# A change to a kernel

A Trainium2 kernel in raw Bass. Each change is traced through the code before it is run; then its result is given, and at the end why.

## The inputs

From the reference program:

~~~python
D_MODEL = 2048
BATCH = 1
SEQ = 256
DEPTH = 2
CTX_LEN = 256
GRID_W = 64
D_MIX = D_MODEL
HEAD_DIM = 128
ATTN_W = D_MIX // 2
N_HEADS = ATTN_W // HEAD_DIM
N_KV_HEADS = 2
GQA_GROUP = N_HEADS // N_KV_HEADS
KV_W = N_KV_HEADS * HEAD_DIM
POOL_W = D_MIX // 4
POOL_WINDOWS = (2, 4, 8, 16)
POOL_GROUPS = len(POOL_WINDOWS)
POOL_GC = POOL_W // POOL_GROUPS
FOURIER_W = D_MIX - ATTN_W - POOL_W
FOURIER_GROUPS = 4
FOURIER_GC = FOURIER_W // FOURIER_GROUPS
OFF_Q = 0
OFF_K = OFF_Q + ATTN_W
OFF_V = OFF_K + KV_W
OFF_POOL = OFF_V + KV_W
OFF_FOURIER = OFF_POOL + POOL_W
OFF_GATE = OFF_FOURIER + FOURIER_W
IN_W = OFF_GATE + D_MIX
Q_BLOCK = 128
ROPE_THETA = 10000.0
AXIS_ROT = HEAD_DIM // 2
EPS = 1e-6
CHUNK = 64
N_EVEN = (DEPTH + 1) // 2
N_ODD = DEPTH // 2
ROPE_THETA_2 = 500000.0
NORM_EPS = 1e-5
A_HEADS = 8
A_HEAD_DIM = 128
A_ROPE_DIM = A_HEAD_DIM // 4
A_NOPE_DIM = A_HEAD_DIM - A_ROPE_DIM
A_V_DIM = 128
A_WIDTH = A_HEADS * A_V_DIM
A_Q_RANK = 512
A_KV_RANK = 256
def setup_inputs(seed=0):
    out = dict(first_inputs(seed))
    for name, value in second_inputs(seed + 1).items():
        if name != "x":
            out[name + "_2"] = value
    return out
def setup_inputs(seed=0):
    import zlib
    import numpy as np
    out = dict(_drawn_inputs(seed))
    spreads = {}
    factors = {'ctx': 2.764,
     'ada_b': 3.637,
     'norm_g': 4.535,
     'q_norm_g': 8.0,
     'k_norm_g': 8.0,
     'pool_scale': 6.022,
     'norm_xattn_2': 8.0,
     'norm_mem_2': 8.0,
     'final_norm_2': 8.079,
     'dsa_cq_norm_2': 3.866,
     'dsa_ckv_norm_2': 8.0,
     'dsa_kidx_norm_2': 3.577,
     'rwkv_w2_2': 3.572,
     'rwkv_a0_2': 3.548,
     'rwkv_k_k_2': 8.0,
     'rwkv_k_a_2': 6.28,
     'rwkv_ln_w_2': 6.966,
     'rwkv_ln_b_2': 7.308,
     's5_lam_re_2': 64.0,
     's5_lam_im_2': 22.056,
     's5_log_dt_2': 25.08,
     's5_b_re_2': 30.808,
     's5_b_im_2': 31.312,
     's5_c_re_2': 30.896,
     's5_c_im_2': 30.944,
     's5_b_glu_2': 39.678,
     'norm_ffn_2': 4.637}
    for name, (base, spread) in spreads.items():
        noise = np.random.default_rng([zlib.crc32(name.encode()), seed]).standard_normal(out[name].shape)
        drawn = base * np.exp(spread * noise) if base else spread * noise
        out[name] = jnp.asarray(drawn.astype(out[name].dtype))
    for name, factor in factors.items():
        out[name] = (out[name] * factor).astype(out[name].dtype)
    return out
~~~

## The kernel

This version passes the check below. Parts that the changes do not touch are left out, as marked.

~~~python
import numpy as np
import concourse.bass as bass
from concourse import mybir
from contextlib import ExitStack
F = mybir.dt.float32
FR = mybir.dt.float32r
I32 = mybir.dt.int32
ACT = mybir.ActivationFunctionType
ALU = mybir.AluOpType
AX = mybir.AxisListType
P = 128
RING = 3
# ... lines 13 to 17 left out
        self.sem, self.n, self.at = sem, 0, {}
    def up(self, key=None, by=1):
        self.n += by
        if key is not None:
            self.at[key] = self.n
        return self.sem, by
    def of(self, key):
        return self.sem, self.at.get(key, 1)
# ... lines 26 to 29 left out
        self.do, self.met = do, {}
    def wait_ge(self, sem, value):
        if value > self.met.get(sem.name, 0):
            self.met[sem.name] = value
            self.do.wait_ge(sem, value)
class Count:
    def matmul(self, *a, **k):
        return self
# ... lines 38 to 40 left out
class Banks:
    def __init__(self, banks):
        self.banks, self.i, self.free = banks, 0, [None] * len(banks)
    def take(self, sig, key):
        j = self.i % len(self.banks)
        self.i += 1
        was, self.free[j] = self.free[j], (sig, key)
        return self.banks[j], (was[0].of(was[1]) if was else (sig.sem, 0))
    def part(self, a, b):
        p = Banks(self.banks[a:b])
        p.free = self.free[a:b]
        return p
# ... lines 53 to 58 left out
def r3(ap, k):
    return ap.rearrange("p (k t) -> p k t", k=k)
class K:
    def __init__(self, nc, ctx, D, at, cat):
# ... lines 63 to 66 left out
        self.act, self.dve, self.gps = sem("act_result"), sem("dve_result"), sem("pool_result")
# ... lines 68 to 73 left out
        self.ps = [ctx.enter_context(nc.psum_tensor(f"ps{i}", [P, 512], F)) for i in range(8)]
# ... lines 75 to 92 left out
        self.sq = [self.scr[:, 1024:2048], self.scr[:, 3072:4096]]
# ... lines 94 to 96 left out
        self.at, self.cat = at, cat
# ... lines 98 to 111 left out
        self.bank = {}
# ... lines 113 to 116 left out
        self.slabs, self.piece, self.raw, self.first, self.out_by = [], [], {}, {}, []
# ... lines 118 to 268 left out
def pe_tile(K, p, op, opkey, freed, side=None, every=4, order=None):
# ... lines 270 to 316 left out
def act_part(K, op, opkey, k, src):
    K.a.do.activation(part(op, 0, k, src), src, ACT.Copy).then_inc(*K.act.up((*opkey, k)))
def dve_part(K, op, opkey, k, src):
    K.v.wait_ge(*K.act.of((*opkey, k)))
    K.v.do.tensor_tensor(part(op, 1, k, src), src, part(op, 0, k, src).bitcast(F), ALU.subtract).then_inc(*K.dve.up((*opkey, k)))
def pe_norm(K, key, kt):
    pe = K.pe
    b, was = K.xb.take(K.act, (*key, "std"))
    K.bank[key] = b
    pe.wait_ge(*was)
    for k in range(kt):
        pe.wait_ge(*(K.dve if k % 2 else K.act).of((*key, "sq", k)))
        t = pe.do.matmul(b[:, 0:256], K.ones, K.sq[k // 4 % 2][:, k % 4 * 256:k % 4 * 256 + 256], start=k == 0, stop=k == kt - 1)
        if k % 4 == 3 or k == kt - 1:
            t.then_inc(*K.prod.up((*key, "sq", k // 4)))
def act_norm_sum(K, key, src, kt, D, eps):
    a = K.a
    for k in range(0, kt, 2):
        if k >= 8:
            a.wait_ge(*K.prod.of((*key, "sq", k // 4 - 2)))
        a.do.activation(K.sq[k // 4 % 2][:, k % 4 * 256:k % 4 * 256 + 256], src(k), ACT.Square).then_inc(*K.act.up((*key, "sq", k)))
    a.wait_ge(*K.prod.of((*key, "sq", (kt - 1) // 4)))
    a.do.activation(K.rstd, K.bank[key][:, 0:256], ACT.Sqrt, bias=K.eps[eps], scale=1.0 / D).then_inc(*K.act.up((*key, "std")))
def dve_norm_sum(K, key, src, kt):
    v = K.v
    for k in range(1, kt, 2):
        if k >= 8:
            v.wait_ge(*K.prod.of((*key, "sq", k // 4 - 2)))
        v.do.tensor_tensor(K.sq[k // 4 % 2][:, k % 4 * 256:k % 4 * 256 + 256], src(k), src(k), ALU.mult).then_inc(*K.dve.up((*key, "sq", k)))
# ... lines 346 to 362 left out
def dve_shifted(K, op, opkey, k, y, shift):
    K.v.wait_ge(*K.act.of((*opkey, k)))
    K.v.do.scalar_tensor_tensor(out=half(op, 1, k), in0=y, scalar=shift(k), in1=half(op, 0, k).bitcast(F), op0=ALU.add,
                                op1=ALU.subtract).then_inc(*K.dve.up((*opkey, k)))
# ... lines 367 to 370 left out
        v.do.scalar_tensor_tensor(out=dst(k), in0=src(k), scalar=gain(k), in1=K.rstd, op0=ALU.mult,
                                  op1=ALU.mult).then_inc(*K.dve.up((*key, "y", k)))
def adder(K, key):
    return K.gps if key in (("nf", 0), ("nf", 1)) else K.dve
def act_square(K, key, k, src, z=0, gain=1.0):
# ... lines 376 to 378 left out
    a.do.activation(K.sqr[z][k % 2] if k else K.acc[z], src, ACT.Square, scale=gain).then_inc(*K.act.up((*key, "sq", k)))
def dve_square(K, key, k, z=0):
    v = K.v
    if k:
        v.wait_ge(*K.act.of((*key, "sq", k)))
# ... lines 384 to 386 left out
def pool_square(K, key, k):
    g = K.g
    g.wait_ge(*K.act.of((*key, "sq", k)))
    if k > 1:
        g.wait_ge(*K.gps.of((*key, "acc", k - 1)))
    g.do.tensor_tensor(K.acc[0], K.acc[0], K.sqr[0][k % 2], ALU.add).then_inc(*K.gps.up((*key, "acc", k)))
def pe_total(K, key, z=0):
    pe = K.pe
    b, was = K.xb.take(K.act, (*key, "std"))
    K.bank[key] = b
# ... lines 397 to 410 left out
    K.a.do.activation(half(op, 0, k), src, ACT.Identity, scale=gain).then_inc(*K.act.up((*opkey, k)))
def dve_scaled(K, op, opkey, k, src, gain):
    K.v.wait_ge(*K.act.of((*opkey, k)))
    K.v.do.scalar_tensor_tensor(out=half(op, 1, k), in0=src, scalar=gain, in1=half(op, 0, k).bitcast(F), op0=ALU.mult,
                                op1=ALU.subtract).then_inc(*K.dve.up((*opkey, k)))
# ... lines 416 to 445 left out
def act_turn(K, h, n, qt):
# ... lines 447 to 450 left out
    a.do.activation(h.pt(n)[:, 0:j, qt * P:(qt + 1) * P], r3(K.bank[h.key("pt", n, qt)][:, 0:h.nk], j),
                    ACT.Copy).then_inc(*K.act.up(h.key("ptc", n, qt)))
# ... lines 453 to 463 left out
def dve_max(K, h, n, qt, mask=None):
# ... lines 465 to 478 left out
def act_exp(K, h, n, qt, masked=False):
# ... lines 480 to 487 left out
    a.do.activation(h.p(n, qt), x, ACT.Exp, bias=st[:, 1:2], scale=SC, accum_out=st[:, 2:3]).then_inc(*K.act.up(h.key("ex", n, qt)))
# ... lines 489 to 498 left out
    K.X = r3(K.place("x1", K.low, 8192), 16)
    K.M = r3(K.place("m", o, 4096), 16)
    K.cst = K.place("const1", o + 4096, 1920)
    o += 4096 + 1920
    con = lambda n: K.cst[:, K.cat[n][0]:K.cat[n][0] + K.cat[n][1]]
    K.cos1, K.sin1, K.perm1, K.csc = con("cos1"), con("sin1"), con("perm1"), con("csc")
    K.cn, K.snneg = r3(con("cn"), 2), r3(con("snneg"), 2)
    ada = K.place("ada", o + 4736, 304)
    K.ada = [ada[:, 96 * i:96 * i + 96].rearrange("p (k s) -> p k s", s=2) for i in range(2)]
    K.sil = ada[:, 0:16]
    K.gsc = ada[:, 192:224].rearrange("p (k s) -> p k s", s=2)
    K.sc, K.sel = ada[:, 224:286], ada[:, 288:290]
    K.fgn = K.sil
    K.KT = r3(K.place("kt", o, 1024), 2)
    K.VT = K.place("vt", o + 1024, 1024).rearrange("p (t d) -> p t d", t=4)
    z = K.place("z", o + 2048, 1920)
    K.qb = [z[:, 256 * i:256 * i + 256] for i in range(3)]
    K.zb = [z[:, 640 * i:640 * i + 640] for i in range(3)]
    K.fw = K.place("fw", o + 3968, 512)
    K.r2 = K.place("r2", o + 4480, 256)
    scr = K.scr
    K.tq = scr[:, 0:256]
    K.tsq = [scr[:, 256:512], scr[:, 512:768]]
    K.row = scr[:, 768:1024]
    K.fb = [scr[:, 1024 + 256 * i:1280 + 256 * i] for i in range(4)]
    K.sg = [scr[:, 3072:3328], scr[:, 3328:3584]]
    K.ub = [scr[:, 2048 + 512 * i:2560 + 512 * i] for i in range(4)]
    K.vb = [scr[:, 1024:1280], scr[:, 1280:1536]]
# ... lines 527 to 570 left out
    K.bank[key] = b
# ... lines 572 to 592 left out
        K.turning = None
# ... lines 594 to 597 left out
        K.turning = K.fills[K.fill[p]]
def before(l, c):
    return (l, c - 1) if c else (0, 23) if l else None
def act_row(K, l, c):
# ... lines 602 to 605 left out
    a.do.activation(K.row, K.bank["ada", l, c][:, 0:256], ACT.Copy).then_inc(*K.act.up(("row", l, c)))
# ... lines 607 to 633 left out
def act_norm1_parts(K, l, s):
# ... lines 635 to 639 left out
    for k in range(16):
        a.wait_ge(*K.dve.of(("n1", l, s, "y", k)))
        a.do.activation(half(K.opa, 0, k), K.M[:, k, :], ACT.Identity, bias=sh(k)).then_inc(*K.act.up(("h", l, s, k)))
# ... lines 643 to 657 left out
        v.do.scalar_tensor_tensor(out=K.M[:, k, :], in0=x_at(K, s)(k), scalar=K.gsc[:, k, s:s + 1], in1=K.rstd, op0=ALU.mult,
                                  op1=ALU.mult).then_inc(*K.dve.up(("n1", l, s, "y", k)))
# ... lines 660 to 779 left out
def act_gates(K, l, s):
    a, p = K.a, K.first["gate", l, s]
    act_feed(K, p)
    for n in range(16):
# ... lines 784 to 787 left out
        a.do.activation(K.sg[n % 2], K.M[:, n, :], ACT.Sigmoid).then_inc(*K.act.up(("gate", l, s, n)))
# ... lines 789 to 800 left out
def act_small(K, what, l, s, n):
# ... lines 802 to 806 left out
    a.do.activation(u[:, 0:w], K.bank[(what + "1", *t)][:, 0:w], ACT.Copy).then_inc(*K.act.up((what + "1", *t)))
# ... lines 808 to 812 left out
    a.do.activation(K.fb[2 + n % 2], K.bank[(what + "2", *t)][:, 0:256], ACT.Copy).then_inc(*K.act.up((what + "2", *t)))
def dve_gates(K, l, s):
    v, p = K.v, K.first["gate", l, s]
    dve_feed(K, p)
    for n in range(16):
        dve_feed(K, ahead(K, p + n))
        dve_sum(K, p + n, K.M[:, n, :]).then_inc(*K.dve.up(("gsum", l, s, n)))
        v.wait_ge(*K.act.of(("gate", l, s, n)))
        v.do.tensor_tensor(K.M[:, n, :], K.M[:, n, :], K.sg[n % 2], ALU.mult).then_inc(*K.dve.up(("gate", l, s, n)))
# ... lines 822 to 837 left out
def dve_small(K, what, l, s, n):
# ... lines 839 to 842 left out
    if what == "pool":
        v.do.scalar_tensor_tensor(out=m, in0=b, scalar=K.col(f"ps{l}", n), in1=m, op0=ALU.mult, op1=ALU.mult).then_inc(*K.dve.up(("pool3", *t)))
# ... lines 845 to 877 left out
    v.do.scalar_tensor_tensor(out=buf, in0=buf, scalar=gain, in1=K.r2, op0=ALU.mult, op1=ALU.mult).then_inc(*K.dve.up(("hnorm", *t, n)))
def dve_rotate(K, t, n, buf):
# ... lines 880 to 885 left out
    v.do.tensor_tensor(buf, buf, K.tq, ALU.add).then_inc(*K.dve.up(("rot", *t, n)))
# ... lines 887 to 940 left out
def act_vturn(K, l, s, n):
    K.a.wait_ge(*K.prod.of(("vv", l, s, n)))
    K.a.do.activation(K.VT[:, 2 * s:2 * s + 2, P * n:P * n + P], r3(K.bank["vv", l, s, n][:, 0:256], 2),
                      ACT.Copy).then_inc(*K.act.up(("vv", l, s, n)))
# ... lines 945 to 996 left out
def pe_heads(K, l, s, h, i):
# ... lines 998 to 1008 left out
    if 0 <= i - 3 < 8:
        n = i - 3
        for qt in range(2):
# ... lines 1012 to 1014 left out
            pe.wait_ge(*K.dve.of((("hnorm" if s else "rot"), *t, n)))
# ... lines 1016 to 1049 left out
def dve_queries(K, l, s):
    v, t, h = K.v, ("q", l, s), heads1(K, l, s)
    for i in range(13):
# ... lines 1053 to 1058 left out
        for k in mix_ready(l, i) if i > 10 else []:
            dve_part(K, K.opa, ("mix", l, s), k, K.M[:, k, :])
        if 0 <= i - 5 < 8:
            n = i - 5
            v.wait_ge(*K.prod.of(h.key("pv", n)))
            v.do.tensor_tensor(K.M[:, n, :], K.bank[h.key("pv", n)][:, 0:256], K.M[:, n, :], ALU.mult).then_inc(*K.dve.up(h.key("out", n)))
        if 0 <= i - 3 < 8:
            for qt in range(2):
                dve_max(K, h, i - 3, qt)
            for k in mix_ready(l, i):
                dve_part(K, K.opa, ("mix", l, s), k, K.M[:, k, :])
# ... lines 1070 to 1092 left out
def act_wout(K, l, s):
# ... lines 1094 to 1096 left out
    else:
        a.wait_ge(*K.dve.of(("att", l, s, "out", 7)))
        a.do.activation(K.sqr[0][0], K.M[:, 0, :], ACT.Copy).then_inc(*K.act.up("mix0"))
        for k in range(15, -1, -1):
# ... lines 1101 to 1104 left out
            act_part(K, K.opb, ("mix", l, s), k, K.M[:, k, :] if k else K.sqr[0][0])
# ... lines 1106 to 1110 left out
def dve_wout(K, l, s):
    v, p = K.v, K.first["wout", l, s]
    v.wait_ge(*K.dve.of(("att", l, s, "out", 7)))
    if l == 0:
        dve_part(K, K.opa, ("mix", l, s), 7, K.M[:, 7, :])
    else:
        for k in range(15, -1, -1):
            dve_part(K, K.opb, ("mix", l, s), k, K.M[:, k, :] if k else K.sqr[0][0])
# ... lines 1119 to 1121 left out
    elif l:
# ... lines 1123 to 1142 left out
        K.turning = (0, c)
# ... lines 1144 to 1193 left out
def places2(K):
    K.x = r3(K.place("x2", K.low, 4096), 16)
    K.mixw = K.place("mix", K.low + 4096, 4096)
    K.mix = r3(K.mixw, 16)
    o = K.rest
    K.opb = K.place("opb", o, 8192, FR)
    ev = K.place("even", o, 8960)
    K.R, K.KK, K.VV = (r3(ev[:, 2048 * i:2048 * i + 2048], 8) for i in range(3))
    K.LO = r3(ev[:, 6144:6912], 3)
    K.cq, K.ckv, K.kid, K.kro = r3(ev[:, 6912:7936], 4), r3(ev[:, 7936:8448], 2), ev[:, 8448:8704], ev[:, 8704:8960]
    K.spare = ev[:, 6912:8960]
    K.rr, K.omu = K.scr[:, 3072:3328], K.scr[:, 3328:3355]
    K.ht = [K.scr[:, 0:256], K.scr[:, 256:512]]
    q = 12288
    d = K.place("dsa", q + 8192, 7168)
    K.wk = d[:, 0:1024]
    K.ckvT = r3(d[:, 3072:3584], 2)
    K.q8, K.qi = r3(d[:, 1024:3072], 8), r3(d[:, 3584:5632], 8)
    K.SC, K.NEG = r3(d[:, 5632:6144], 2), r3(d[:, 6144:6656], 2)
    K.rot = [d[:, 6656 + 256 * i:6912 + 256 * i] for i in range(2)]
    dc, e = K.mixw[:, 2048:2820], K.scr
    K.dc, K.tab = dc, K.mixw[:, 2820:3844].rearrange("p (a b t) -> p a b t", a=2, b=2)
    K.permA, K.permI, K.inv, K.allow = dc[:, 0:P], dc[:, P:256], dc[:, 256:260], r3(dc[:, 260:772], 2)
    K.an, K.turns, K.iota = (e[:, 512 + 256 * i:768 + 256 * i] for i in range(3))
    K.sqd, K.rsd = [e[:, 1280 + 256 * i:1536 + 256 * i] for i in range(4)], [e[:, 2304 + 256 * i:2560 + 256 * i] for i in range(3)]
    K.sfi, K.wix = e[:, 3360:3362], r3(e[:, 3392:3424], 2)
    w = K.place("rwkv", q, 16384)
    i0 = K.piece[K.first["mixout", 0]][4]
    K.lent = {i0: ("kkn", 3), i0 + 1: ("oc", 3), i0 + 2: ("oc", 3)}
    lora, ra, rb = (K.ring[:, i % RING, :] for i in K.lent)
    eight = lambda a, k: r3(a[:, 512 * k:512 * k + 512], 8)
    K.lwA, K.aaA, K.kkA = ([eight(w, 4 * a + n) for n in range(4)] for a in range(3))
    K.by_chunk = [w[:, 2048 * a:2048 * a + 2048].rearrange("p (n i t) -> p i n t", n=4, i=8) for a in range(3)]
    K.L, K.Wi = w[:, 6144:6656], eight(w[:, 6656:7168], 0)
    K.Wp = w[:, 7168:7688].rearrange("p (i t) -> p i t", i=8)
    u = w[:, 8192:16384]
    K.LW = r3(lora[:, 0:3072], 3)
    K.A, K.RW = ([eight(u[:, a:a + 1024], d) for a in (7168, 0, 1024)] for d in range(2))
    K.BR, K.KA, K.KR = ([eight(u[:, a:a + 1536], d) for a in (2048, 5632)] for d in range(3))
    K.gg = [eight(u, 7 + n) for n in range(4)]
    K.gg_by = u[:, 3584:5632].rearrange("p (n i t) -> p i n t", n=4, i=8)
    K.VTc, K.BTc, K.KTc = ([eight(ra, 2 * a + d) for d in range(2)] for a in range(3))
    K.cmask = ra[:, 3584:4096]
    K.S, K.Ss, K.Rb, K.Ub = [eight(rb, d) for d in range(2)], eight(rb, 2), eight(rb, 3), eight(rb, 4)
    K.Pd, K.Qd, K.X0, K.X1, K.Tt, K.Px, K.oc, K.osq = (eight(K.scr, d) for d in range(8))
    K.rkb, K.T = ([eight(K.spare, 2 * d + a) for d in range(2)] for a in range(2))
    K.kksq = r3(w[:, 6144:8192], 8)
    K.rc = rc = K.place("rwkc", o + 8960, 1920)
    m = lambda d: rc[:, 64 * d:64 * d + 64]
    K.mU, K.mUi, K.u16, K.l16, K.l32, K.l64, K.i64 = (m(d) for d in range(7))
    K.b64, K.ind, K.spread = rc[:, 448:576], rc[:, 576:832].rearrange("p (i h) -> p i h", i=8), rc[0:32, 832:1856]
# ... lines 1245 to 1257 left out
    u5 = K.place("s5u", o, 11056)
    K.U = r3(u5[:, 0:4096], 16)
    K.row5 = [u5[:, 8192 + 1024 * i:9216 + 1024 * i] for i in range(2)]
    K.BT5 = K.row5
    e = u5[:, 10240:11056]
    K.ph5, K.r45, K.lre5, K.lim5, K.fr5, K.fi5 = (e[:, 64 * i:64 * i + 64] for i in range(6))
    K.half5, K.io5 = [e[:, 384:386], e[:, 386:388]], e[:, 456:712]
    f = K.place("s5", q, 16384)
    rot = lambda a, x, n, w: [a[:, x + w * i:x + w * i + w] for i in range(n)]
    z = (K.first["odin"] + 14) % 2 * 4096
    K.TC, K.TB = [K.mixw, f[:, 4096 - z:8192 - z]], [u5[:, 4096:8192], f[:, z:z + 4096]]
    K.an5 = rot(u5, 8192, 2, 512)
    K.K5, K.aq, K.at5 = K.scr[:, 0:1536], K.scr[:, 1536:2048], K.scr[:, 2048:2560]
    K.sq5, K.wv5 = rot(K.scr, 2560, 2, 256), rot(K.scr, 3072, 2, 512)
# ... lines 1272 to 1279 stand in the diff
def pe_evin(K):
    for n in range(35):
        side = None if n else pe_totals(K, ("nf",), ("nm", 0))
        pe_tile(K, K.first["evin"] + n, K.opa, ("nm", 0, "h"), (K.dve, ("evs", n)), side, 6)
        pe_dsa_ahead(K, n)
def shifted(K, n):
    m = 32 if n == 34 else P
    d = (K.R, K.KK, K.VV)[n // 8 - 1][:, n % 8, :] if n < 32 else K.LO[0:m, n - 32, :]
    mu = K.col("mu", n - 8) if n < 32 else K.col("mul", n - 32)
    return d, K.ht[n % 2][0:m], mu[0:m], K.omu[0:m, n - 8:n - 7]
# ... lines 1290 to 1358 left out
def pe_dsa_ahead(K, n):
    pe = K.pe
    if n in (9, 11, 13):
# ... lines 1362 to 1366 left out
        pe.wait_ge(*K.act.of((key, "sq")))
# ... lines 1368 to 1387 left out
def act_dsa_ahead(K, n):
# ... lines 1389 to 1394 left out
    if n in (8, 10, 12):
        key, src, _, _ = dsa_norms(K)[(n - 8) // 2]
        a.wait_ge(*K.dve.of(("evn", {8: 3, 10: 5, 12: 6}[n])))
        for k, x in enumerate(src):
            a.do.activation(K.sqd[k], x, ACT.Square).then_inc(*K.act.up((key, "sq")))
    if n == 20:
        a.wait_ge(*K.load["dsac"].of("dsac"))
        a.wait_ge(*K.prod.of("wix"))
        a.do.activation(K.wix, r3(K.bank["wix"][:, 0:256], 2)[:, :, 32:48], ACT.Copy, scale=1.0 / 32).then_inc(*K.act.up("wix"))
        a.do.activation(K.kro, K.kro, ACT.Copy, scale=K.inv[:, 2:3]).then_inc(*K.act.up("kro"))
    if n in (23, 28):
        i = (n - 23) // 5
        a.wait_ge(*K.dve.of(("angle", i)))
        a.do.activation(dsa_tables(K)[2 * i + 1], K.an, ACT.Sin).then_inc(*K.act.up())
        a.do.activation(K.turns, K.an, ACT.Sin, scale=0.5).then_inc(*K.act.up(("sine", i)))
def dve_dsa_ahead(K, n):
    v, an, y, tab = K.v, K.an, K.turns, dsa_tables(K)
# ... lines 1412 to 1427 left out
    for i in range(2):
        m = n - 19 - 5 * i
        if m == 0:
            v.wait_ge(*K.dve.now())
            v.do.tensor_scalar(an, K.iota, K.sfi[:, 1:2], K.inv[:, i:i + 1], ALU.add, ALU.mult).then_inc(*K.dve.up())
            v.wait_ge(*K.dve.now())
            v.do.tensor_scalar(y, an, float(1 / (2 * np.pi)), MAG, ALU.mult, ALU.add).then_inc(*K.dve.up())
# ... lines 1435 to 1437 left out
        if m in (1, 2):
            for cc in ((C1,), (C2, C3))[m - 1]:
                v.wait_ge(*K.dve.now())
                v.do.scalar_tensor_tensor(out=an, in0=y, scalar=-cc, in1=an, op0=ALU.mult, op1=ALU.add).then_inc(*K.dve.up())
        if m == 3:
            v.wait_ge(*K.dve.now())
            v.do.tensor_scalar(an, an, 3.1415925, -3.1415925, ALU.min, ALU.max).then_inc(*K.dve.up(("angle", i)))
# ... lines 1445 to 1450 left out
    if n in (32, 33):
# ... lines 1452 to 1454 left out
        v.do.tensor_tensor(an, K.bank[key][:, 0:256], sin, ALU.mult).then_inc(*K.dve.up((*key, "sin")))
        v.do.tensor_tensor(buf, buf, cos, ALU.mult).then_inc(*K.dve.up())
        v.wait_ge(*K.dve.now())
        v.do.tensor_tensor(buf, buf, an, ALU.add).then_inc(*K.dve.up((*key, "done")))
def rotated(K):
    return K.rot
# ... lines 1461 to 1599 left out
def act_dsa(K):
# ... lines 1601 to 1603 left out
    a.do.activation(K.ckvT.rearrange("p a b -> p (a b)"), K.bank["ckvT"][:, 0:512], ACT.Copy).then_inc(*K.act.up("ckvT"))
    for n in range(11):
        if n < 8:
            a.wait_ge(*K.prod.of(done_of("qidx", n)))
            a.do.activation(K.qi[:, n, :], K.bank["qidx", n][:, 0:256], ACT.Copy).then_inc(*K.act.up(("qidx", n)))
# ... lines 1609 to 1618 left out
    for n in range(8):
        a.wait_ge(*K.prod.of(done_of("uq", n)))
        a.do.activation(K.q8[:, n, :], K.bank["uq", n][:, 0:256], ACT.Copy).then_inc(*K.act.up(("uq", n)))
# ... lines 1622 to 1624 left out
    for i in range(13):
        if i < 8:
# ... lines 1627 to 1631 left out
            a.do.activation(ql(K, i), K.bank["lat", i][:, 0:512], ACT.Copy).then_inc(*K.act.up(("lat", i)))
# ... lines 1633 to 1638 left out
        if 0 <= i - 3 < 8:
# ... lines 1640 to 1643 left out
            a.do.activation(olat(K, n), K.bank[h.key("pv", n)][:, 0:512], ACT.Copy).then_inc(*K.act.up(("ol", n)))
# ... lines 1645 to 1681 left out
def dve_select(K):
    v = K.v
    def of(qt):
        return K.SC[:, qt, :], K.m8[:, qt, :], *(K.scr[:, 1536 + 1024 * qt + 256 * i:1792 + 1024 * qt + 256 * i] for i in range(4))
    def at(key, qt):
# ... lines 1687 to 1751 left out
def pe_bank(K, banks, key, freed):
    b, was = banks.take(*freed)
    K.bank[key] = b
    K.pe.wait_ge(*was)
    return b
# ... lines 1757 to 1774 left out
def pe_columns(K):
# ... lines 1776 to 1778 left out
    for j in range(4):
        bs = [pe_bank(K, K.wide, ("p" + name, j), (K.act, (name, 2 * j + 1))) for name in ("lw", "aa")]
# ... lines 1781 to 1823 left out
def act_columns(K):
# ... lines 1825 to 1831 left out
    for j in range(4):
        a.wait_ge(*K.prod.of(("pgg", j)))
        for i in range(2):
            a.do.activation(K.gg_by[:, 2 * j + i, :, :], r3(K.bank["pgg", j][:, 256 * i:256 * i + 256], 4),
                            ACT.Copy).then_inc(*K.act.up(("gg", j)))
# ... lines 1837 to 1861 left out
def act_prepare(K, n):
# ... lines 1863 to 1880 left out
    for i in range(8):
        a.do.activation(K.rkb[n % 2][:, i, :], chunk_of(K.R, n)[:, i, :], ACT.Copy, scale=K.col("r_k", i)).then_inc(*K.act.up(("Rr", n)))
# ... lines 1883 to 1929 left out
def act_turned(K, n):
    a = K.a
    for name, dst in (("VT", K.VTc), (None, None), ("BT", K.BTc), ("KT", K.KTc)):
        yield
        if name:
            a.wait_ge(*K.prod.of(("p" + name, n)))
            a.do.activation(dst[n % 2], bank8(K, ("p" + name, n)), ACT.Copy).then_inc(*K.act.up((name, n)))
# ... lines 1937 to 2005 left out
def act_inverse(K, n):
# ... lines 2007 to 2010 left out
    a.do.activation(K.Pd, bank8(K, ("P2", n)), ACT.Copy).then_inc(*K.act.up(("Pd", n, 1)))
    a.do.activation(K.Qd, bank8(K, ("Q2", n)), ACT.Copy).then_inc(*K.act.up(("Qd", n, 1)))
    yield
    a.wait_ge(*K.prod.of(("P4", n)))
    a.do.activation(K.Qd, bank8(K, ("Q4", n)), ACT.Copy).then_inc(*K.act.up(("Qd", n, 2)))
    a.do.activation(K.Pd, bank8(K, ("P4", n)), ACT.Copy).then_inc(*K.act.up(("Pd", n, 2)))
    yield
    a.wait_ge(*K.prod.of(("P4T", n)))
    a.do.activation(K.Qd, bank8(K, ("Q8", n)), ACT.Copy).then_inc(*K.act.up(("Qd", n, 3)))
    yield
    yield
    for j in range(2):
        a.wait_ge(*K.prod.of(("pTt", n, j)))
        a.do.activation(K.Tt, bank8(K, ("pTt", n, j)), ACT.Copy).then_inc(*K.act.up(("Tt", n, j)))
        a.wait_ge(*K.prod.of(("pPx", n, j)))
        a.do.activation(K.Px, bank8(K, ("pPx", n, j)), ACT.Copy).then_inc(*K.act.up(("Px", n, j)))
# ... lines 2027 to 2060 left out
def pe_chunk(K, n):
# ... lines 2062 to 2087 left out
    pe_by_head_onto(K, K.bank["po", n], K.BR[d], K.Ub, last=True).then_inc(*K.prod.up(("po", n)))
    yield
def act_chunk(K, n):
    a = K.a
    for name, dst in (("Rb", K.Rb), ("Ub", K.Ub)):
        a.wait_ge(*K.prod.of(("p" + name, n)))
        a.do.activation(dst, bank8(K, ("p" + name, n)), ACT.Copy).then_inc(*K.act.up((name, n)))
# ... lines 2095 to 2127 left out
def dve_finish(K, n):
# ... lines 2129 to 2134 left out
    v.do.tensor_tensor(oc, bank8(K, ("po", n)), along(K.omean), ALU.subtract).then_inc(*K.dve.up(("oc", n)))
# ... lines 2136 to 2333 left out
def act_xvturn(K, l, n):
    K.a.wait_ge(*K.prod.of(("xv", l, n)))
    K.a.do.activation(K.VX[:, :, P * n:P * n + P], r3(K.bank["xv", l, n][:, 0:256], 2), ACT.Copy).then_inc(*K.act.up(("xv", l, n)))
# ... lines 2337 to 2472 left out
def act_s5_columns(K):
# ... lines 2474 to 2487 left out
    a.do.activation(K.lamT, K.bank["lamT"][0:64, 0:256], ACT.Copy).then_inc(*K.act.up("lamT"))
def dve_s5_columns(K):
# ... lines 2490 to 2549 left out
    tt(fi, fi, x, ALU.subtract)
    tt(fi, fi, ph2, ALU.mult, "fi")
def dve_s5_table(K, j):
# ... lines 2553 to 2560 left out
    if which == "c":
        over = lambda a: a[:, :, None].broadcast_to([P, 64, 16])
        a, b = (over(K.lre5), over(K.lim5)) if j else (over(K.fr5), over(K.fi5))
# ... lines 2564 to 2574 left out
    for c in range(2):
        v.do.tensor_tensor(dst[c], src[c], a, ALU.mult).then_inc(*K.dve.up())
        yield
        for h in range(2):
            s = slice(g // 2 * h, g // 2 * h + g // 2)
# ... lines 2580 to 2582 left out
            v.do.tensor_tensor(dst[c][:, s], dst[c][:, s], T, ALU.add if c else ALU.subtract).then_inc(*K.dve.up(("table", j)))
            yield
def act_s5_pads(K, j):
# ... lines 2586 to 2589 left out
    for u in range(4 * j, 4 * j + 4):
# ... lines 2591 to 2594 left out
        for q in range(2):
# ... lines 2596 to 2601 left out
            a.do.activation(o, i, ACT.Copy, scale=K.half5[which == "b"][:, q:q + 1]).then_inc(*K.act.up(("pad", u)))
# ... lines 2603 to 2619 left out
def pool_s5_rows_back(K):
# ... lines 2621 to 2623 left out
    for c in range(2):
        for r in range(4):
            for q in range(2):
                at = 32 * r + 16 * q
                rows = K.D["s5lam"].rearrange("(m r) (c q t) -> r c q m t", r=4, c=2, q=2)[r, c, q]
                g.do.dma_start(K.row5[c][at:at + 16, :].rearrange("p (m t) -> p m t", m=16),
                               rows[None].broadcast_to([16, 16, 64])).then_inc(*K.load["row5"].up("row5", 16))
# ... lines 2631 to 2682 left out
def pool_odin(K):
    g, p = K.g, K.first["odin"]
# ... lines 2685 to 2700 left out
    for rt in K.rt5:
        g.do.memset(r3(rt, 4)[:, :, 0:1], 0.0).then_inc(*K.gps.up("zeros"))
    pool_s5_angle(K, 1)
    pool_feed(K, p + 15)
def sp_s5_tables(K):
    sp, p = K.sp, K.first["odin"]
# ... lines 2707 to 2711 left out
    sp.wait_ge(*K.prod.of(("z5", 3)))
    load_b(K, sp, 2)
    sp.wait_ge(*K.prod.of(("y5", 3)))
    load_c(K, sp, 2)
    sp.wait_ge(*K.prod.of(("z5", 7)))
    load_b(K, sp, 3)
    sp.wait_ge(*K.prod.of(("y5", 7)))
    load_c(K, sp, 3)
ORDER_K = {0: 2, 3: 3, 6: 1, 9: 0}
def pe_odin(K):
    for n in range(16):
        side = None if n else pe_totals(K, ("nm", 1))
        pe_tile(K, K.first["odin"] + n, K.opa, ("nm", 1, "h"), (K.dve, ("us", n)), side, 6)
# ... lines 2725 to 2733 stand in the diff
    pe = K.pe
    b, was = K.xb.take(K.act, ("K", s))
    K.bank["K", s] = b
    pe.wait_ge(*was)
    pe.wait_ge(*K.load["kc"].of(("kc", s)))
    pe.wait_ge(*K.act.of(("bt", s)))
    C = K.TC[0].rearrange("p (k j c i) -> p k j c i", k=4, j=16, c=2)
    B = K.BT5[s % 2].rearrange("p (c j i) -> p c j i", c=2, j=16)
    for m in range(4):
        for c in range(2):
            for q in range(4):
                t = pe.do.matmul(b[32 * q:32 * q + 32, 96 * m:96 * m + 96], B[:, c, 4 * m + q, :], C[:, 0:3, 4 * m + q, c, :],
                                 start=c == 0, stop=c == 1)
    t.then_inc(*K.prod.up(("K", s)))
def act_odin(K):
    a, p = K.a, K.first["odin"]
    for n in range(16):
# ... lines 2751 to 2753 left out
        if n in ORDER_K:
            s = ORDER_K[n]
            a.wait_ge(*K.load["bt%d" % (s % 2)].of(("bt", s)))
            a.do.activation(K.BT5[s % 2][:, 512:1024], K.BT5[s % 2][:, 512:1024], ACT.Copy, scale=-1.0).then_inc(*K.act.up(("bt", s)))
        if n - 1 in ORDER_K:
            s = ORDER_K[n - 1]
            a.wait_ge(*K.prod.of(("K", s)))
            a.do.activation(K.K5[:, 384 * s:384 * s + 384], K.bank["K", s][:, 0:384], ACT.Copy).then_inc(*K.act.up(("K", s)))
# ... lines 2762 to 2765 left out
def dve_odin(K):
    v, p, steps = K.v, K.first["odin"], dve_s5(K)
# ... lines 2768 to 2778 left out
def pool_s5_angle(K, m):
# ... lines 2780 to 2783 left out
    else:
        g.wait_ge(*K.gps.of(("angle5", m - 1)))
    four = in_fours(K.io5)[:, :, 0][:, None, None, :].broadcast_to([P, 2, 4, 64])
    turn = of_step(K.ph5, 2 * m, 2)[:, :, :, None].broadcast_to([P, 2, 4, 64])
    g.do.tensor_tensor(K.aq.rearrange("p (d m k) -> p d m k", d=2, m=4), four, turn, ALU.mult).then_inc(*K.gps.up(("turn5", m)))
    g.wait_ge(*K.act.of(("whole5", m)))
    g.do.tensor_scalar(K.at5, K.at5, -MAG, None, ALU.add).then_inc(*K.gps.up())
    g.wait_ge(*K.gps.now())
    if m >= 2:
        g.wait_ge(*K.act.of(("tab", 2 * m - 3)))
    g.do.tensor_tensor(K.an5[m % 2], K.aq, K.at5, ALU.subtract).then_inc(*K.gps.up(("angle5", m)))
def act_s5_whole(K, m):
# ... lines 2796 to 2808 stand in the diff
    a.do.activation(sq, sq, ACT.Square).then_inc(*K.act.up())
    if n >= 3:
        a.wait_ge(*K.dve.of(("w", n - 3)))
    a.do.activation(r3(rt, 4)[:, :, 1:64], of_step(K.r45, n)[:, 0, :, None].broadcast_to([P, 4, 63]), ACT.Copy).then_inc(*K.act.up())
    a.wait_ge(*K.act.now())
# ... lines 2814 to 2820 stand in the diff
        pe_s5_out(K, s, 0)
        if s < 2:
            pe_s5_in(K, s + 2)
        pe_s5_out(K, s, 1)
def pe_s5_in(K, s):
# ... lines 2826 to 2832 stand in the diff
            for c in range(2):
                for q in range(4):
                    q0 = 32 * q
                    t = pe.do.matmul(bs[q][:, 256 * c + 64 * m:256 * c + 64 * m + 64], B[q0:q0 + 32, 3 - r, m, c, :],
                                     K.U[q0:q0 + 32, 4 * s + m, 64 * r:64 * r + 64], start=r + m + c == 0, stop=r + m + c == 7)
# ... lines 2838 to 2913 stand in the diff
        if n in (10, 14):
            dve_s5_out(K, n - 8)
            dve_s5_out(K, n - 7)
        yield
    for i in range(10, 16):
        dve_s5_out(K, i)
def dve_s5_out(K, i):
    v = K.v
    v.wait_ge(*K.prod.of(("y5", i // 2 * 2 + 1)))
    v.do.scalar_tensor_tensor(out=K.U[:, i, :], in0=K.U[:, i, :], scalar=K.col("sd", i),
                              in1=K.bank["y5", i // 4, i // 2 % 2][:, 256 * (i % 2):256 * (i % 2) + 256],
                              op0=ALU.mult, op1=ALU.add).then_inc(*K.dve.up(("u5", i)))
def pool_s5(K):
    g = K.g
    slab_split(K, g, K.first["odin"] + 15)
# ... lines 2929 to 2938 stand in the diff
def pe_glu(K):
    for n in range(16):
        pe_tile(K, K.first["glu"] + n, K.opa, ("gl",), (K.dve, ("gls", n)))
def act_glu(K):
    a, p = K.a, K.first["glu"]
    a.wait_ge(*K.prod.of(("y5", 15)))
    a.wait_ge(*K.dve.of(("u5", 15)))
    act_feed(K, p)
    a.wait_ge(*K.act.now())
# ... lines 2948 to 2953 left out
def dve_glu(K):
    v, p = K.v, K.first["glu"]
    v.wait_ge(*K.prod.of(("y5", 15)))
# ... lines 2957 to 2969 left out
def dve_last(K):
# ... lines 2971 to 2974 left out
    for i in range(4):
        s = slice(4 * i, 4 * i + 4)
        v.do.tensor_tensor(K.mix[:, s, :], K.mix[:, s, :], K.rstd[:, None, :].broadcast_to([P, 4, 256]),
# ... lines 2978 to 3024 left out
def pool_program(K):
# ... lines 3026 to 3037 left out
    g.wait_ge(*K.prod.of(("y5", 15)))
# ... lines 3039 to 3046 left out
def program(nc, D, out, at, cat):
    with ExitStack() as ctx:
        k = K(nc, ctx, D, at, cat)
# ... lines 3050 to 3103 left out
def host_arrays(inp):
# ... lines 3105 to 3112 left out
    for l in L:
        cols += [(f"ada_b{l}", col(inp["ada_b"][l])), (f"norm_g{l}", col(inp["norm_g"][l])),
                 (f"qg{l}", col(inp["q_norm_g"][l])), (f"kg{l}", col(inp["k_norm_g"][l])),
                 (f"ps{l}", col(inp["pool_scale"][l]))]
    cols += [("fg", col(inp["final_norm_g"]))]
    host_arrays2(inp, o, cols)
    at, n = {}, 0
    for k, v in cols:
        at[k] = (n, v.shape[1])
# ... lines 3122 to 3133 left out
    return o, at, cat
def host_consts2():
    c = {}
    n = np.arange(256)
    c["iota"] = np.broadcast_to(n.astype(np.float32), (P, 256))
    th = np.float32(500000.0)
    def inv(rot):
        return (th ** (-np.arange(0, rot, 2, dtype=np.float32) / np.float32(rot))).astype(np.float32)
# ... lines 3142 to 3238 left out
def kernel(**inputs):
# ... lines 3240 to 3243 left out
    arrays, at, cat = host_arrays({n: _np.asarray(v) for n, v in inputs.items()})
# ... lines 3245 to 3254 left out
~~~

## The check

Each version is built for the chip and then run in the instruction-level simulator with its race detector on. The run must end, and the outputs must be finite and agree with the reference within bounds. A version can fail by a data race, a semaphore race, a deadlock, NaN or inf, wrong values, a read of memory that it has not written, or a refusal by the build. The simulator fills memory that was never written with NaN and refuses most reads of bytes that still belong to an earlier tile.

## Change 1, to the kernel above

~~~diff
--- before.py
+++ after.py
@@ -1272,8 +1272,8 @@
     i0 = K.piece[K.first["glu"]][4]
     K.lent5 = (i0 + 1, i0 + 2)
     ra, rb = (K.ring[:, i % RING, :] for i in K.lent5)
-    K.cs5, K.rt5 = rot(ra, 0, 3, 768), rot(ra, 2304, 3, 256)
-    K.m5 = [ra[:, 3072:4096], u5[:, 9216:10240]]
+    K.cs5, K.rt5 = rot(ra, 0, 3, 768) + [u5[:, 9216:9984]], rot(ra, 2304, 3, 256)
+    K.m5 = [ra[:, 3072:3584], ra[:, 3584:4096]]
     K.p5 = rot(rb, 0, 4, 1024) + rot(f, 8192, 4, 1024)
 def xb(K, i):
     return K.x[:, i, :]
@@ -2725,9 +2725,8 @@
         if n in ORDER_K:
             pe_s5_direct(K, ORDER_K[n])
         if n == 12:
-            at = K.ps.index(K.bank["tile", K.first["odin"] + 10])
-            K.z5b = Banks([K.ps[i] for i in (3, 4, 5, 6, 7, at)])
-            K.y5b = Banks([K.ps[i] for i in range(3) if i != at])
+            last = [K.bank["tile", K.first["odin"] + n] for n in (10, 11, 12)]
+            K.z5b, K.y5b = Banks(K.ps[3:8] + last[0:2]), Banks(last[2:3])
             K.pe.wait_ge(*K.act.of(("K", 0)))
             pe_s5_in(K, 0)
 def pe_s5_direct(K, s):
@@ -2796,13 +2795,13 @@
     K.a.wait_ge(*K.gps.of(("turn5", m)))
     K.a.do.activation(K.at5, K.aq, ACT.Copy, scale=1.0, bias=MAG).then_inc(*K.act.up(("whole5", m)))
 def act_s5_tables(K, n):
-    a, an, sq, c, rt = K.a, K.an5[n // 2 % 2][:, 256 * (n % 2):256 * (n % 2) + 256], K.sq5[n % 2], K.cs5[n % 3], K.rt5[n % 3]
+    a, an, sq, c, rt = K.a, K.an5[n // 2 % 2][:, 256 * (n % 2):256 * (n % 2) + 256], K.sq5[n % 2], K.cs5[n % 4], K.rt5[n % 3]
     a.wait_ge(*K.gps.of(("angle5", n // 2)))
     if n < 3:
         a.wait_ge(*K.gps.of("zeros"))
-    else:
-        a.wait_ge(*K.dve.of(("p", n - 3)))
-        a.wait_ge(*K.gps.of(("p", n - 3)))
+    elif n >= 4:
+        a.wait_ge(*K.dve.of(("p", n - 4)))
+        a.wait_ge(*K.gps.of(("p", n - 4)))
     a.do.activation(c[:, 256:512], an, ACT.Sin, scale=-6.283185).then_inc(*K.act.up())
     a.do.activation(sq, an, ACT.Sin, scale=3.1415925).then_inc(*K.act.up())
     a.wait_ge(*K.act.now())
@@ -2814,7 +2813,7 @@
     a.do.activation(c[:, 0:256], sq, ACT.Copy, scale=-2.0, bias=1.0).then_inc(*K.act.up())
     a.do.activation(c[:, 512:768], sq, ACT.Copy, scale=2.0, bias=-1.0).then_inc(*K.act.up(("tab", n)))
 def pe_s5(K):
-    K.pe.wait_ge(*K.dve.of(("u", 13)))
+    K.pe.wait_ge(*K.dve.of(("u", 14)))
     pe_s5_in(K, 1)
     K.pe.wait_ge(*K.dve.of(("u", 15)))
     for s in range(4):
@@ -2826,7 +2825,9 @@
     pe = K.pe
     pe.wait_ge(*K.load[LOADED_B[s]].of(("tb", s)))
     pe.wait_ge(*K.dve.of(("u", 4 * s + 3)))
-    bs = [pe_bank(K, K.z5b, ("z5", 4 * s + q), (K.dve, ("m1", 4 * s + q))) for q in range(4)]
+    bs = [pe_bank(K, K.z5b, ("z5", 4 * s + q), (K.dve, ("p", 4 * s + q))) for q in range(4)]
+    if s:
+        pe.wait_ge(*K.act.of(("w", 4 * s - 4)))
     B = K.TB[s % 2].rearrange("p (k m c t) -> p k m c t", k=4, m=4, c=2)
     for r in range(4):
         for m in range(4):
@@ -2838,76 +2839,83 @@
     t.then_inc(*K.prod.up(("z5", 4 * s + 3)))
 def pe_s5_out(K, s, h):
     pe = K.pe
-    b = pe_bank(K, K.y5b, ("y5", s, h), (K.dve, ("u5", 4 * s + 2 * h + 1)))
+    b = pe_bank(K, K.z5b if (s, h) == (3, 1) else K.y5b, ("y5", s, h), (K.dve, ("u5", 4 * s + 2 * h + 1)))
     pe.wait_ge(*K.act.of(("K", 0)))
     if s:
         pe.wait_ge(*K.load["tc%d" % (s % 2)].of(("tc", s)))
-    pe.wait_ge(*K.dve.of(("x", 4 * s + 3)))
+    pe.wait_ge(*K.dve.of(("p", 4 * s + 3)))
     pe.wait_ge(*K.gps.of(("x", 4 * s + 3)))
     C = K.TC[s % 2].rearrange("p (k j c i) -> p k j c i", k=4, j=16, c=2)
     direct = K.K5.rearrange("p (m k i) -> p m k i", m=16, k=3)
     for m in (2 * h, 2 * h + 1):
         y = b[:, 256 * (m % 2):256 * (m % 2) + 256]
-        for z in range(2):
+        for z in range(3):
             for q in range(4):
-                pe.do.matmul(y[32 * q:32 * q + 32, 192:256], C[:, 0, 4 * m + q, z, :],
-                             K.p5[4 * s % 8 + q][:, 512 * z + 64 * m:512 * z + 64 * m + 64], start=z == 0, stop=z == 1)
+                pe.do.matmul(y[32 * q:32 * q + 32, 192:256], C[:, 0, 4 * m + q, z // 2, :],
+                             K.p5[4 * s % 8 + q][:, 256 * z + 64 * m:256 * z + 64 * m + 64], start=z == 0, stop=z == 2)
         for k in range(3):
             for q in range(4):
                 q0 = 32 * q
                 pe.do.matmul(y[q0:q0 + 32, 64 * k:192], direct[q0:q0 + 32, 4 * s + m, k, :], K.U[q0:q0 + 32, 4 * s + m, 0:192 - 64 * k],
                              start=k == 0, stop=False)
         for r in range(3):
-            for z in range(2):
+            for z in range(3):
                 for q in range(4):
-                    t = pe.do.matmul(y[32 * q:32 * q + 32, 64 * r + 1:64 * r + 64], C[:, r + 1, 4 * m + q, z, :],
-                                     K.p5[4 * s % 8 + q][:, 512 * z + 64 * m:512 * z + 64 * m + 63], start=False, stop=r == 2 and z == 1)
+                    t = pe.do.matmul(y[32 * q:32 * q + 32, 64 * r + 1:64 * r + 64], C[:, r + 1, 4 * m + q, z // 2, :],
+                                     K.p5[4 * s % 8 + q][:, 256 * z + 64 * m:256 * z + 64 * m + 63], start=False, stop=r == 2 and z == 2)
     t.then_inc(*K.prod.up(("y5", 4 * s + 2 * h + 1)))
 def act_s5(K):
     a = K.a
     for n in range(3, 16):
         if n % 2 == 0:
             act_s5_whole(K, n // 2)
+        act_s5_rows(K, n - 3)
         act_s5_tables(K, n)
+    for n in (13, 14, 15):
+        act_s5_rows(K, n)
     for i in range(16):
         a.wait_ge(*K.dve.of(("u5", i)))
         a.do.activation(K.U[:, i, :], K.U[:, i, :], ACT.Gelu_apprx_tanh).then_inc(*K.act.up(("gelu", i)))
+def act_s5_rows(K, n):
+    K.a.wait_ge(*K.dve.of(("w", n)))
+    if n >= 2:
+        K.a.wait_ge(*K.gps.of(("p", n - 2)))
+    K.a.do.activation(K.wv5[n % 2], K.bank["z5", n][:, 0:512], ACT.Copy).then_inc(*K.act.up(("w", n)))
 def slab_split(K, e, p):
     e.wait_ge(*K.hi.of((p, 1)))
     e.wait_ge(*K.lo.of(p))
     e.wait_ge(*K.lo2.of(p))
 def dve_s5(K):
     v = K.v
-    for n in range(17):
+    for n in range(18):
+        m = n - 1
         if n < 16:
-            c, b, M = K.cs5[n % 3], K.bank["z5", n][:, 0:512], K.m5[n % 2]
+            c, b, M = K.cs5[n % 4], K.bank["z5", n][:, 0:512], K.m5[n % 2]
+            over = lambda a: a[:, None, :].broadcast_to([P, 2, 256])
             v.wait_ge(*K.prod.of(("z5", n // 4 * 4 + 3)))
             v.wait_ge(*K.act.of(("tab", n)))
-            v.do.tensor_tensor(M[:, 512:1024], b, c[:, 256:768], ALU.mult).then_inc(*K.dve.up(("m2", n)))
-            v.do.tensor_tensor(M[:, 0:512], b, c[:, 0:512], ALU.mult).then_inc(*K.dve.up(("m1", n)))
-        yield
-        m = n - 1
+            v.do.tensor_tensor(r3(M, 2), r3(b, 2), over(c[:, 256:512]), ALU.mult).then_inc(*K.dve.up(("m2", n)))
+        if n < 16:
+            v.wait_ge(*K.dve.of(("m2", n)))
+            v.do.tensor_tensor(r3(b, 2), r3(b, 2), over(c[:, 0:256]), ALU.mult).then_inc(*K.dve.up(("m1", n)))
+        yield
         if 0 <= m < 16:
-            wv, rt, M = K.wv5[m % 2], K.rt5[m % 3], K.m5[m % 2]
-            v.wait_ge(*K.dve.of(("zz", m)))
-            if m >= 2:
-                v.wait_ge(*K.gps.of(("p", m - 2)))
+            w, rt = K.bank["z5", m][:, 0:512], K.rt5[m % 3]
             for o in range(2):
-                v.do.tensor_tensor_scan(wv[:, 256 * o:256 * o + 256], rt, M[:, 512 * o:512 * o + 256], 0.0, ALU.mult, ALU.add).then_inc(*K.dve.up(("w", m)))
+                h = slice(256 * o, 256 * o + 256)
+                v.wait_ge(*K.dve.of(("zz", m, o)))
+                v.do.tensor_tensor_scan(w[:, h], rt, w[:, h], 0.0, ALU.mult, ALU.add).then_inc(*K.dve.up(("w", m)))
         if n < 16:
-            M = K.m5[n % 2].rearrange("p (o h t) -> p o h t", o=2, h=2)
             v.wait_ge(*K.dve.of(("m1", n)))
-            v.do.tensor_tensor(M[:, :, 0], M[:, :, 0], M[:, :, 1], ALU.subtract).then_inc(*K.dve.up(("zz", n)))
+            v.do.tensor_tensor(b[:, 0:256], b[:, 0:256], M[:, 256:512], ALU.subtract).then_inc(*K.dve.up(("zz", n, 0)))
+            v.do.tensor_tensor(b[:, 256:512], b[:, 256:512], M[:, 0:256], ALU.add).then_inc(*K.dve.up(("zz", n, 1)))
         if 0 <= m < 16:
             v.wait_ge(*K.dve.of(("w", m)))
             if m == 0:
                 slab_split(K, v, K.first["odin"] + 15)
             if m >= 8:
                 v.wait_ge(*K.prod.of(("y5", m // 4 * 4 - 5)))
-            v.do.tensor_tensor(K.p5[m % 8][:, 0:512], wv, K.cs5[m % 3][:, 0:512], ALU.mult).then_inc(*K.dve.up(("p", m)))
-            x = K.p5[m % 8]
-            v.wait_ge(*K.dve.of(("p", m)))
-            v.do.tensor_tensor(x[:, 0:256], x[:, 0:256], x[:, 256:512], ALU.add).then_inc(*K.dve.up(("x", m)))
+            v.do.tensor_tensor(K.p5[m % 8][:, 0:512], w, K.cs5[m % 4][:, 0:512], ALU.mult).then_inc(*K.dve.up(("p", m)))
         if n in (7, 11, 15):
             dve_s5_out(K, n - 7)
             dve_s5_out(K, n - 6)
@@ -2929,10 +2937,10 @@
     for n in range(16):
         if n % 2 and (n + 3) // 2 < 8:
             pool_s5_angle(K, (n + 3) // 2)
-        g.wait_ge(*K.dve.of(("w", n)))
+        g.wait_ge(*K.act.of(("w", n)))
         if n >= 8:
             g.wait_ge(*K.prod.of(("y5", n // 4 * 4 - 5)))
-        g.do.tensor_tensor(K.p5[n % 8][:, 512:1024], K.wv5[n % 2], K.cs5[n % 3][:, 256:768], ALU.mult).then_inc(*K.gps.up(("p", n)))
+        g.do.tensor_tensor(K.p5[n % 8][:, 512:1024], K.wv5[n % 2], K.cs5[n % 4][:, 256:768], ALU.mult).then_inc(*K.gps.up(("p", n)))
         x = K.p5[n % 8]
         g.wait_ge(*K.gps.of(("p", n)))
         g.do.tensor_tensor(x[:, 512:768], x[:, 512:768], x[:, 768:1024], ALU.add).then_inc(*K.gps.up(("x", n)))
~~~

### Trace

1. Hunks in order.
- Places: `cs5` grows to four tables, the fourth at `u5[:, 9216:9984]`; `m5` becomes two 512-wide buffers at `ra` 3072 and 3584.
- `pe_odin`: `z5b` gets seven banks (`ps[3:8]`, tiles 10 and 11), `y5b` one (tile 12).
- `act_s5_tables`: `cs5[n % 4]`, waits on `("p", n - 4)`.
- `pe_s5`: waits `u 14` instead of `u 13`.
- `pe_s5_in`: banks are freed by DVE `p`, plus ACT `w(4s-4)`.
- `pe_s5_out`: three products per term; (3,1) takes a `z5b` bank.
- `act_s5_rows` is new: it copies the scanned PSUM bank to `wv5`.
- `dve_s5`: multiply, combine and scan in place in PSUM; `x` on DVE is gone.
- `pool_s5`: waits ACT `w`, reads `cs5[n % 4]`.

2. Space. `cs5[0..2]` fills `ra` 0:2304, `rt5` 2304:3072, `m5` 3072:4096, so the 4096-word slab is exactly full. The fourth table is 768 words inside the old `m5[1]`, below `e` at 10240 and above `an5`, which ends at 9216. It shares bytes with `BT5[1]`, last read by the direct matmuls of `s=1` at n=6. ACT waits `K.prod.of(("K", s))` for s=1 at n=7, and first writes `cs5[3]` in `act_s5` at n=3. That orders it.

3. Table reuse. Trip 3 has no `p` wait, but `cs5[3]` is fresh and `rt5[0]` is guarded by `K.dve.of(("w", n - 3))`. Trip 4 waits DVE and Pool `p 0`; trip 15 waits `p 11`. DVE's `p` follows `m2` and `m1`, so all readers are covered. For Pool, does ACT `w(n)` imply `tab(n)`? Rows n are issued after tables n on ACT (rows 0 at trip 3, rows 13 after tables 15), so the later count includes the table.

4. Tile banks. The old code found tile 10 in `range(3)`, which points to a rotation of three; the allocation itself is left out. Tiles 13, 14 and 15 then reuse the banks of 10, 11 and 12. `pe_s5_in(K, 0)` uses `ps[3..6]`. `pe_s5_in(K, 1)` takes ps7, tile 10's, tile 11's and ps3, after `u 14`. The y bank is tile 15's and is taken after `u 15`. These fit.

5. Seven-bank rotation. z5 7 reuses z5 0: `p 0`, ACT `w 0`. z5 8..11 reuse z5 1..4: `p 1..4`, ACT `w 4`. z5 12..15 reuse z5 5..8: `p 5..8`, ACT `w 8`. y5 (3,1) is take 16, bank index 2, last z5 9. Its `p 9` wait covers DVE, and Pool `x 15` implies ACT `w 15` before the first matmul. Every reader is covered.

6. Arithmetic. With c = cos and s' = the negated sine, M becomes (zr·s', zi·s') and the bank (zr·c, zi·c). The combines give zr·c − zi·s' and zi·c + zr·s', as the old strided subtract with −c did. In the output, columns 0 and 256 multiply `C[..., 0]` and the summed column 512 multiplies `C[..., 1]` (`z // 2`). The removed DVE sum is replaced by PSUM accumulation with `stop` at z=2. The result is the same.

7. DVE ordering and legality. `m1` overwrites what `m2` reads and waits for it. Each combine waits `m1`; each scan waits its `zz`; `p` waits `w`, whose recorded count is the second scan. M reuse at trip n follows the wait for `zz(n-2, 1)` in trip n−1. Each instruction has one PSUM tensor input; the other is SBUF, and PSUM writes are fp32. The in-place scan uses identical element ranges.

8. `wv5`. ACT writes `wv5[n % 2]` after Pool `p(n-2)`. Pool reads it after ACT `w(n)`. Both directions are ordered.

9. Deadlock with one y bank.
- in1 needs `p 0`, from DVE trip 1. out(0,0) needs `p 3` and Pool `x 3`; DVE trip 4 needs from PE z5 7 only.
- in2 needs `p 4` (trip 5) and ACT `w 4`. DVE trip 7 frees u5 1, letting out(0,1) run; trip 9 waits y5 3.
- out(1,0) needs u5 3, from trip 10. in3 precedes trip 12. out(1,1) needs u5 5, from trip 11; trip 13 waits y5 7.
- out(2,0) needs u5 7 (trip 14); out(2,1) needs u5 9 (trip 15). The tail 10..15 alternates with outs (3,0) and (3,1).
- ACT at trip 4 first does `whole 2`; Pool reaches `turn5 2` after ACT `w 0`, given at trip 3. At trip 14, `turn5 7` needs ACT `w 10`, given at trip 13.
- SP needs y5 3 before B slab 3, and in3 comes after out(1,0). No cycle appears. The interleaving of `steps` in `dve_odin` is left out, but the yields keep their positions.

10. Shared PSUM reads. Is `act_s5_rows` ordered against DVE's `p(m)`? Both wait for DVE `w(m)`, neither waits for the other, and both read `K.bank["z5", m]`. ACT's copy and DVE's multiply can therefore overlap in one bank on all quadrants. The Trainium skill's page "PSUM — Partial Sum Buffer" counts read against read from two engines as a collision on the chip. Two combines on the next bank sit between `w(m)` and `p(m)` on DVE, which only makes overlap less likely. No byte is written by either access, so there is no conflict in values. The hazard stays open for a detector that counts simultaneous bank reads.

11. After the stage. The glu operand follows gelu, which follows `u5` of every block, so the borrowed banks are finished before glu tiles write them.

12. Weighing. Values, reuse and progress all close. The riskiest new access is ACT's read of the scanned bank: its write-side hazards within the stage are closed by `K.a.wait_ge(*K.dve.of(("w", n)))`, by `pe.wait_ge(*K.act.of(("w", 4 * s - 4)))` and, for y5 (3,1), by the wait for Pool `x 15` (step 5). The read-read bank overlap of step 10 is the only open fault, and would show as a bank conflict. Since a race usually needs a writer, a pass is forecast by a narrow margin.

Verdict before the run: it passes the check (chance of passing: 60 in 100).

### Result

The version failed with a data race.

~~~text
PsumBankConflict: PSUM bank conflict (core 0): DVE READ(ps3) and the earlier Activation READ(ps3) both use PSUM bank 3, partitions 0-31, and nothing orders them: the earlier instruction is Activation instruction #1911 and engine DVE is only synchronized with Activation instructions through #1904.
Prior Instruction I-28752 : ACT Activation wait:S[dve_result]>=2240 out=[dt.float32@scr_55_set+3072:[[4096, 128], [1, 512]]] in=[dt.float32@ps3_set:[[512, 128], [1, 512]], 0, 1, 0] func=ActivationFunctionType.Copy  update:S[act_result]++1
Current Instruction I-35323 : DVE TensorTensor wait:S[w_low_pool]>=367 out=[dt.float32@ring_49_set+8192:[[12288, 128], [1, 512]]] in=[dt.float32@ps3_set:[[512, 128], [1, 512]], dt.float32@ring_49_set+4096:[[12288, 128], [1, 512]]] op=AluOpType.mult  update:S[dve_result]++1
~~~

## Trying a fix

Step 10 found this: ps3 holds z5 0, Activation #1911 is `act_s5_rows`, and the DVE multiply is `p(0)`, synchronized only through #1904. DVE needs ACT's `w(m)` before each `p(m)`; every other DVE access to that bank precedes `w`.

~~~diff
--- before.py
+++ after.py
@@ -2912,4 +2912,5 @@
         if 0 <= m < 16:
             v.wait_ge(*K.dve.of(("w", m)))
+            v.wait_ge(*K.act.of(("w", m)))
             if m == 0:
                 slab_split(K, v, K.first["odin"] + 15)
~~~

Each `p(m)` now follows the ACT copy, so the two reads cannot overlap. The risk is a cycle: ACT `w(m)` needs DVE `w(m)`, Pool `p(m-2)` and tables through `m+2`, which need only DVE `p(m-2)`; none needs `p(m)`. The failing run also reached ACT's row 0 before DVE's `p(0)`, so leaving `act_odin` does not depend on it. Left-out feed lines or a later bank fault hidden so far remain possible. Chance of passing: 82 in 100.

The patched version passed the check.

The run confirms that `v.wait_ge(*K.act.of(("w", m)))` removes the conflict and brings in no deadlock; the patched version was not run on a chip. The patch cures the fault. It gives up the overlap of DVE's `p(m)` with ACT's Copy, and it also holds `p(m)` behind what ACT issues or waits for before that Copy, such as tables `m+2` and Pool `p(m-2)`. The forecast's "which need only DVE `p(m-2)`" is false: tables `m+2` also wait for DVE `w(m-1)`, through `K.dve.of(("w", n - 3))`, and for Pool's `angle5` and `p(m-2)`. For odd `m`, `act_s5_whole` with its wait for Pool's `turn5` also stands ahead of row `m`. None of these reopens a cycle.

## Why change 1 failed

The rule that decides the case is in the message and on the Trainium skill's page "PSUM — Partial Sum Buffer": two engines may not use one bank × quadrant at once, reads included. Before the change DVE alone read the z5 bank, for `m1` and `m2`. The scan wrote `wv5` in SBUF, and Pool read it there.

A chip is exposed too. If the reads overlap, the page gives `PSUM_COLLISION` and mostly wrong data (not run).

The trace in hindsight. Step 10 found the exact pair and went wrong in weighing it. It said "No byte is written by either access, so there is no conflict in values". The PSUM page it cited says the opposite, because colliding readers mostly get wrong data. Step 12 then rested on "Since a race usually needs a writer", though the run reported a READ against READ bank conflict as a data race.

The printed waits were enough to settle the matter.

The patched version keeps the buffers and the bank rotation that steps 2 to 5 check, and it passed. Step 12's closing lines order the Copy only after the scans and before PE's refill. They do not order it against the multiply.

To carry over. When a change makes a second engine read a PSUM bank that the first engine still reads, look for a semaphore between the two reads. A shared wait on the last writer does not order them, and read against read counts as a conflict per bank and quadrant.
